# A change to a kernel

A Trainium2 kernel in Tile. Each change is traced through the code before it is run; then its result is given, and at the end why.

## The inputs

From the reference program:

~~~python
D_MODEL = 1024
BATCH = 1
SEQ = 1024
DEPTH = 1
GRID_W = 64
CTX_LEN = 256
EPS = 1e-6
F_GROUPS = 4
F_GROUP_DIM = 128
F_WIDTH = F_GROUPS * F_GROUP_DIM
DN_HEADS = 4
DN_DK = 128
DN_DV = 128
DN_WIDTH = DN_HEADS * DN_DV
DN_CONV = 3
DN_CHUNK = 64
MLA_HEADS = 8
MLA_Q_LORA = 384
MLA_KV_LORA = 256
MLA_NOPE = 64
MLA_ROPE = 32
MLA_V = 64
MLA_WIDTH = MLA_HEADS * MLA_V
ROPE_BASE = 10000.0
Q_BLOCK = 128
N_BRANCH = 3
BRANCH_WIDTH = 512
IN_WIDTHS = (F_WIDTH, F_WIDTH,
             DN_HEADS * DN_DK, DN_HEADS * DN_DK, DN_WIDTH, DN_WIDTH, 4 * DN_HEADS,
             MLA_Q_LORA, MLA_KV_LORA, MLA_ROPE, MLA_WIDTH,
             N_BRANCH * D_MODEL)
D_IN = 2 * F_WIDTH + 2 * DN_HEADS * DN_DK + 2 * DN_WIDTH + 4 * DN_HEADS + MLA_Q_LORA + MLA_KV_LORA + MLA_ROPE + MLA_WIDTH + N_BRANCH * D_MODEL
kernel_name = 'hybrid_fourier_deltanet_mla_diffusion_trunk'
_drawn_inputs = setup_inputs
def setup_inputs(seed: int = 0) -> dict:
    key = jax.random.key(seed)
    ks = jax.random.split(key, 24)
    f32 = jnp.float32
    def nrm(k, shape, fan_in):
        return jax.random.normal(k, shape, f32) * (fan_in ** -0.5)
    def gain(k, shape):
        return 1.0 + 0.02 * jax.random.normal(k, shape, f32)
    dt = jnp.exp(jax.random.uniform(ks[10], (DEPTH, 2, DN_HEADS), f32, math.log(1e-3), math.log(1e-1)))
    dn_dt_bias = dt + jnp.log(-jnp.expm1(-dt))
    dn_a_log = jnp.log(jax.random.uniform(ks[11], (DEPTH, 2, DN_HEADS), f32, 1.0, 16.0))
    return {
        'x': jax.random.normal(ks[0], (BATCH, SEQ, D_MODEL), f32),
        'c': jax.random.normal(ks[1], (BATCH, D_MODEL), f32),
        'ctx': jax.random.normal(ks[2], (BATCH, CTX_LEN, D_MODEL), f32),
        'c_ctx': jax.random.normal(ks[3], (D_MODEL,), f32),
        'w_mod': nrm(ks[4], (DEPTH, D_MODEL, 3 * D_MODEL), D_MODEL),
        'b_mod': 0.02 * jax.random.normal(ks[5], (DEPTH, 3 * D_MODEL), f32),
        'g_pre': gain(ks[6], (DEPTH, D_MODEL)),
        'g_post': gain(ks[7], (DEPTH, D_MODEL)),
        'w_in': nrm(ks[8], (DEPTH, D_MODEL, D_IN), D_MODEL),
        'f_w': nrm(ks[9], (DEPTH, F_GROUPS, F_GROUP_DIM, F_GROUP_DIM), F_GROUP_DIM),
        'dn_conv': nrm(ks[12], (DEPTH, DN_CONV, 2 * DN_HEADS * DN_DK + DN_WIDTH), DN_CONV),
        'dn_a_log': dn_a_log,
        'dn_dt_bias': dn_dt_bias,
        'dn_norm': gain(ks[13], (DEPTH, DN_DV)),
        'mla_q_norm': gain(ks[14], (DEPTH, MLA_Q_LORA)),
        'mla_w_uq': nrm(ks[15], (DEPTH, MLA_Q_LORA, MLA_HEADS * (MLA_NOPE + MLA_ROPE)), MLA_Q_LORA),
        'mla_kv_norm': gain(ks[16], (DEPTH, MLA_KV_LORA)),
        'mla_w_ukv': nrm(ks[17], (DEPTH, MLA_KV_LORA, MLA_HEADS * (MLA_NOPE + MLA_V)), MLA_KV_LORA),
        'w_branch': nrm(ks[18], (DEPTH, N_BRANCH, BRANCH_WIDTH, D_MODEL), BRANCH_WIDTH),
        'w_out': nrm(ks[19], (DEPTH, D_MODEL, D_MODEL), D_MODEL),
    }
def setup_inputs(seed=0):
    import zlib
    import numpy as np
    out = dict(_drawn_inputs(seed))
    spreads = {}
    factors = {'g_pre': 3.803, 'g_post': 5.822, 'dn_norm': 7.34, 'mla_q_norm': 8.0, 'mla_kv_norm': 8.0}
    for name, (base, spread) in spreads.items():
        noise = np.random.default_rng([zlib.crc32(name.encode()), seed]).standard_normal(out[name].shape)
        drawn = base * np.exp(spread * noise) if base else spread * noise
        out[name] = jnp.asarray(drawn.astype(out[name].dtype))
    for name, factor in factors.items():
        out[name] = (out[name] * factor).astype(out[name].dtype)
    return out
~~~

## The kernel

This version passes the check below. Parts that the changes do not touch are left out, as marked.

~~~python
from contextlib import ExitStack
import numpy as np
import concourse.bass as bass
import concourse.tile as tile
from concourse import mybir
FP32 = mybir.dt.float32
F32R = mybir.dt.float32r
AF = mybir.ActivationFunctionType
ALU = mybir.AluOpType
AX = mybir.AxisListType
PSUM = bass.MemoryType.PSUM
DRAM = bass.MemoryType.DRAM
P = 128
# ... lines 14 to 17 left out
EPS = 1e-6
H = 4
HM = 8
KR = 96
DVE_PL = ()
LAST_PL = (5, 7, 9)
# ... lines 24 to 31 stand in the diff
SH = 7
PFB, PHB = 8, 5
M_FX, M_FZ, M_Q, M_K, M_V, M_Z, M_CQ, M_CKV, M_MZ, M_G = 0, 4, 8, 12, 16, 20, 24, 27, 29, 33
M_SMALL = 57
NT_IN = 58
GROUP0 = (M_SMALL, M_K, M_K + 1, M_K + 2, M_K + 3, M_V, M_V + 1, M_V + 2, M_V + 3)
# ... lines 38 to 47 left out
MK_ID, MK_LE, MK_GE, MK_LT, MK_GT, MK_OFF, MK_DIAG = 0, 1, 2, 3, 4, 5, 8
NMK = 10
# ... lines 50 to 56 left out
def rope_const():
    rows = L // 64
    row = np.repeat(np.arange(rows, dtype=np.float32), 64)
    col = np.tile(np.arange(64, dtype=np.float32), rows)
    inv = (np.float32(10000.0) ** (-np.arange(8, dtype=np.float32) / np.float32(8))).astype(np.float32)
    ar, ac = row[:, None] * inv, col[:, None] * inv
    ang = np.concatenate([ar, ar, ac, ac], -1).astype(np.float32)
    sign = np.concatenate([-np.ones(8), np.ones(8), -np.ones(8), np.ones(8)]).astype(np.float32)
    cos = np.cos(ang).T.astype(np.float32)
    sin = (np.sin(ang) * sign).T.astype(np.float32)
# ... lines 67 to 81 left out
def cols(v, n):
    return np.ascontiguousarray(np.asarray(v).reshape(n, P).T)
PERM32 = np.concatenate([np.arange(8, 16), np.arange(0, 8), np.arange(24, 32), np.arange(16, 24)])
def prep(inp):
# ... lines 86 to 89 left out
    d["xT"] = np.ascontiguousarray(np.concatenate([x.T, f("ctx")[0].T], 1))
# ... lines 91 to 101 left out
    big = np.concatenate([w[:, o[0]:o[6]], w[:, o[7]:o[9]], w[:, o[10]:o[12]]], 1)
    kpe = w[:, o[9]:o[10]]
    small = np.concatenate([kpe, kpe[:, PERM32], w[:, o[6]:o[7]], np.zeros((1024, 48), w.dtype)], 1)
    d["win"] = np.concatenate([mtiles(big), mtiles(small)], 0)
# ... lines 106 to 116 left out
    d["mk"] = masks_const()
# ... lines 118 to 126 left out
    def tile(self, shape, dt, name, bufs=1):
        return self.of.get(name, self.rest).tile(shape, dt, name=name, bufs=bufs)
class K:
# ... lines 130 to 137 left out
    def bc(self, ap, shape):
        return ap.broadcast_to(shape)
    def split(self, raw, hi, lo):
        nc = self.nc
        if self.smode == "pool":
            nc.gpsimd.tensor_scalar(out=hi, in0=raw, scalar1=1.0, scalar2=None, op0=ALU.mult)
            nc.gpsimd.tensor_tensor(out=lo, in0=raw, in1=hi, op=ALU.subtract)
        else:
            nc.scalar.copy(out=hi, in_=raw)
            nc.gpsimd.tensor_tensor(out=lo, in0=raw, in1=hi, op=ALU.subtract)
# ... lines 148 to 162 left out
    def mm3(self, out, whi, wlo, rhi, rlo, ks, start=True, stop=True):
        nc = self.nc
        n = len(ks)
        for j, k in enumerate(ks):
# ... lines 167 to 169 left out
    def inproj_g(self, mt, ctx=False):
        hi, lo = self.wload(self.a["win"][mt], KT)
        if ctx:
            ps = self.psmm.tile([P, 512], FP32, name="mm", bufs=2)[:, 0:LC]
            self.mm3(ps, hi, lo, lambda k: self.hchi[:, k, :], lambda k: self.hclo[:, k, :], range(KT))
            yield ps
            return
        for c in range(2):
# ... lines 178 to 180 left out
            yield ps
    def inproj(self, mt, ctx=False):
        return list(self.inproj_g(mt, ctx))
    def build(self):
        with ExitStack() as es:
# ... lines 186 to 201 left out
            self.ybd = dr.tile([H, P, L], FP32, name="ybd")
            self.yad = dr.tile([H, P, L], FP32, name="yad")
# ... lines 204 to 206 left out
            self.zbd = dr.tile([H, P, L], FP32, name="zbd")
            self.tcd = dr.tile([8, P, L], FP32, name="tcd")
            self.mabd = dr.tile([8, P, L], FP32, name="mabd")
            self.kqd = dr.tile([H, 4, P, L], FP32, name="kqd")
# ... lines 211 to 213 left out
            self.keep = esk.enter_context(tc.tile_pool(name="keep", bufs=1))
            esc = ExitStack()
            hcp = esc.enter_context(tc.tile_pool(name="hcp", bufs=1, side="right"))
            self.hchi = hcp.tile([P, KT, LC], F32R, name="hchi")
            self.hclo = hcp.tile([P, KT, LC], F32R, name="hclo")
            esp = ExitStack()
            self.psmm = esp.enter_context(tc.tile_pool(name="psmm", bufs=2, space=PSUM))
# ... lines 221 to 227 stand in the diff
                    for h in range(H):
                        yield from self.lat_load(h)
                ld = loads()
                for i, _ in enumerate(self.gdn_ctx(pcs[1:5], pcs[5:9])):
                    for _ in range(FILLC[i % len(FILLC)] if i >= FC0 else 0):
                        next(ld, None)
                for _ in ld:
                    pass
            esc.close()
            with tc.tile_pool(name="fp", bufs=1, side="right", reuse_waits="tile") as self.fp:
                self.fourier()
            with ExitStack() as esg:
# ... lines 240 to 248 stand in the diff
            with tc.tile_pool(name="pre", bufs=1, side="right", reuse_waits="tile") as self.pre:
                self.merge_ab()
                esh.close()
                esq = ExitStack()
                self.kq = es.enter_context(tc.tile_pool(name="kq", bufs=1, reuse_waits="tile"))
# ... lines 254 to 259 left out
    def load_const(self):
# ... lines 261 to 265 left out
        self.mk = cp.tile([P, NMK, P], FP32, name="mk")
        nc.sync.dma_start(out=self.mk[:, 0], in_=a["mk"][:, 0])
# ... lines 268 to 283 left out
    def ipow(self, out, in_, e):
# ... lines 285 to 287 left out
        self.nc.gpsimd.tensor_tensor(out=out, in0=in_, in1=s.broadcast_to(n), op=ALU.pow)
    def prologue(self):
        nc, tc, a = self.nc, self.tc, self.a
        with ExitStack() as es:
            xp = es.enter_context(tc.tile_pool(name="xp", bufs=1, side="right"))
            xt = [xp.tile([P, LT], FP32, name=f"xt{k}") for k in range(KT)]
            sc = self.sc
            nc.scalar.activation(out=sc, in_=self.c2, func=AF.Tanh, scale=0.5)
            nc.vector.scalar_tensor_tensor(out=sc, in0=sc, scalar=1.0, in1=self.c2, op0=ALU.add, op1=ALU.mult)
            acc = xp.tile([P, LT], FP32, name="acc")
            def mod_part(s, b):
                row = self.mod_row(2 * s + b, 2, lambda: xp.tile([P, 1024], FP32, name="wm", bufs=4))
                rs = xp.tile([2, 512], FP32, name="mrow", bufs=1)
                nc.scalar.copy(out=rs, in_=row)
                ps = self.pp([P, 8]).rearrange("p (k j) -> p k j", j=2)
                for kk in range(4):
                    nc.tensor.transpose(out=ps[:, kk, :], in_=rs[:, kk * P:(kk + 1) * P],
                                        identity=self.mk[0:2, MK_ID, 0:2])
                ms = slice(8 * s + 4 * b, 8 * s + 4 * b + 4)
                nc.vector.scalar_tensor_tensor(out=self.mod[:, ms], in0=ps, scalar=0.5,
                                               in1=self.bmod[:, ms].unsqueeze(2).broadcast_to([P, 4, 2]),
                                               op0=ALU.mult, op1=ALU.add)
                if s == 1:
                    ks = slice(4 * b, 4 * b + 4)
                    nc.vector.scalar_tensor_tensor(out=self.gs[:, ks], in0=self.mod[:, ms], scalar=1.0,
                                                   in1=self.gpre[:, ks].unsqueeze(2).broadcast_to([P, 4, 2]),
# ... lines 314 to 336 left out
            for b, n in ((0, 4), (4, 4), (8, 2)):
                rp = self.g([P, n * P])
                for t in range(n):
                    dg = xp.tile([P, P], FP32, name="dg", bufs=4)
                    nc.vector.tensor_scalar(out=dg, in0=self.mk[:, MK_ID, :], scalar1=r10[:, b + t:b + t + 1], scalar2=None,
                                            op0=ALU.mult)
                    nc.tensor.matmul(rp[:, t * P:(t + 1) * P], self.ones, dg, start=True, stop=True)
                nc.scalar.copy(out=rb[:, b * P:(b + n) * P], in_=rp)
# ... lines 345 to 347 left out
            pl = [self.pp([P, 512]) for _ in range(2)]
# ... lines 349 to 352 left out
            for i in range(0, ng, 2):
                m = min(2, ng - i)
                nc.tensor.matmul(pc[i // 2][:, 0:m, :].rearrange("p a (b c) -> p (a b) c", c=P), zr,
                                 zr.unsqueeze(1).broadcast_to([P, 2 * m, P]), start=True, stop=False)
            for k in range(KT):
# ... lines 358 to 366 left out
                for j, sl, dhi, dlo in ((0, slice(0, L), self.hhi[:, k, :], self.hlo[:, k, :]),
# ... lines 368 to 370 left out
                    sh = self.mod[:, k, j:j + 1]
                    nc.scalar.activation(out=dhi, in_=hk[:, sl], func=AF.Identity, bias=sh)
                    nc.vector.scalar_tensor_tensor(out=dlo, in0=hk[:, sl], scalar=sh, in1=dhi,
                                                   op0=ALU.add, op1=ALU.subtract)
# ... lines 375 to 383 left out
            nc.sync.dma_start(out=self.mk[:, 1:], in_=a["mk"][:, 1:])
            nc.sync.dma_start(out=self.par, in_=a["par"])
            nc.sync.dma_start(out=self.rv, in_=a["rvec"][0:1, 0:16].broadcast_to([P, 16]))
# ... lines 387 to 411 left out
    def gates_ab(self, smc, sml):
        nc, gp, kp = self.nc, self.gp, self.keep
        sm = gp.tile([P, L], FP32, name="lk", bufs=2)
        smx = gp.tile([P, L], FP32, name="lk", bufs=2)
        nc.scalar.copy(out=smx[0:80, 0:LC], in_=smc[0:80])
        for c in range(2):
            nc.scalar.copy(out=sm[0:80, c * 512:(c + 1) * 512], in_=sml[c][0:80])
# ... lines 419 to 421 left out
        idn = self.mk[:, MK_ID, :]
# ... lines 423 to 426 left out
        nc.vector.tensor_tensor(out=x, in0=ab_ps[:, :, 0:8],
                                in1=self.rv[:, 8:16].unsqueeze(1).broadcast_to([P, 10, 8]), op=ALU.add)
        b = gp.tile([P, 10, 8], FP32, name="abb")
        nc.scalar.activation(out=b, in_=ab_ps[:, :, 8:16], func=AF.Exp, scale=-1.0)
        nc.vector.tensor_scalar(out=b, in0=b, scalar1=1.0, scalar2=None, op0=ALU.add)
        self.beta = kp.tile([P, 2, 10, H], FP32, name="beta")
# ... lines 433 to 436 left out
        nc.scalar.activation(out=ax, in_=ax, func=AF.Exp, scale=-1.0)
        nc.scalar.activation(out=ax, in_=ax, func=AF.Ln, bias=1.0)
        nc.vector.scalar_tensor_tensor(out=x, in0=x, scalar=0.0, in1=ax, op0=ALU.max, op1=ALU.add)
        ea = gp.tile([P, 8], FP32, name="ea")
        nc.scalar.activation(out=ea, in_=self.rv[:, 0:8], func=AF.Exp)
        nc.vector.tensor_scalar(out=ea, in0=ea, scalar1=-1.0, scalar2=None, op0=ALU.mult)
        self.gg = kp.tile([P, 2, 10, H], FP32, name="gg")
# ... lines 444 to 456 stand in the diff
            for d, g_ in enumerate((gf, gb)):
                nc.tensor.matmul(e_ps[:, row, d * 40:(d + 1) * 40], self.mk[:, mks[d], :], g_, start=True, stop=True)
        nc.tensor.matmul(e_ps[:, 2, :], self.ones, self.gg.rearrange("p d c h -> p (d c h)"), start=True, stop=True)
        self.ex = kp.tile([P, 3, 2, 10, H], FP32, name="ex")
        self.Sc = kp.tile([P, H, 2, P], FP32, name="Sc")
# ... lines 462 to 465 left out
    def t4(self, n=L):
        return self.gp.tile([P, L], FP32, name="t4", bufs=self.nb["t4"])[:, 0:n]
    def conv_part(self, p, cv, b, w):
        nc, m = self.nc, p.shape[1]
        nc.scalar.activation(out=cv[:, b:b + m], in_=p, func=AF.Copy, scale=w[:, 1:2])
# ... lines 471 to 474 left out
    def silu2(self, cv, out):
        th = self.t4()
        self.nc.scalar.activation(out=th, in_=cv, func=AF.Tanh, scale=0.5)
        self.nc.vector.scalar_tensor_tensor(out=out, in0=th, scalar=1.0, in1=cv, op0=ALU.add, op1=ALU.mult)
    def conv_silu(self, chunks, j, out):
        nc = self.nc
        cv = self.t4()
        w = self.conv[:, j, :]
        b = 512
        a = next(chunks)
# ... lines 485 to 487 left out
        yield
        p = next(chunks)
# ... lines 490 to 495 left out
    def k_rows(self, kT, al, tok, ktok, bk, beta, eD):
        nc, gp = self.nc, self.gp
        idn = self.mk[:, MK_ID, :]
        ssk = gp.tile([P, 8], FP32, name="ssk", bufs=2)
        for b in range(2):
# ... lines 501 to 503 left out
            nc.scalar.copy(out=ktok(b), in_=tp)
            sq = self.t4(512)
# ... lines 506 to 513 left out
        nc.vector.tensor_tensor(out=bk[:, 0], in0=beta, in1=rk2.unsqueeze(1).broadcast_to([P, 2, 8]), op=ALU.mult)
        nc.vector.tensor_scalar(out=bk[:, 1], in0=bk[:, 0], scalar1=-1.0, scalar2=None, op0=ALU.mult)
        nc.vector.tensor_tensor(out=bk[:, 2], in0=bk[:, 1], in1=eD, op=ALU.mult)
        return ivk
    def v_rows(self, vT, al, tok, vtok, ivk):
        nc = self.nc
        idn = self.mk[:, MK_ID, :]
        for b in range(2):
# ... lines 522 to 524 left out
            nc.vector.tensor_tensor(out=vtok(b), in0=tp, in1=ivk[:, 4 * b:4 * b + 4].unsqueeze(2).broadcast_to([P, 4, P]),
                                    op=ALU.mult)
    def lat_load(self, h):
        nc, gp = self.nc, self.gp
# ... lines 529 to 532 left out
        yield from self.conv_silu(self.inproj_g(M_K + h), 4 + h, kT)
# ... lines 534 to 537 left out
        yield
        vT = self.t4()
        yield from self.conv_silu(self.inproj_g(M_V + h), 8 + h, vT)
# ... lines 541 to 543 left out
        yield
        qT = gp.tile([P, L], FP32, name="lk", bufs=2)
        yield from self.conv_silu(self.inproj_g(M_Q + h), h, qT)
        nc.sync.dma_start(out=self.kqd[h, 1], in_=qT)
        sqq = self.t4()
# ... lines 549 to 553 left out
        yield
# ... lines 555 to 571 left out
        nc.vector.scalar_tensor_tensor(out=br, in0=ps, scalar=0.5, in1=br, op0=ALU.mult, op1=ALU.add)
        nc.sync.dma_start(out=self.gd[:, 512 * c:512 * c + 512], in_=br)
    def gdn_prep(self, kap, qap, gsl, bsl):
        nc, gp, mk = self.nc, self.gp, self.mk
        n = 4
# ... lines 577 to 610 stand in the diff
            if qap is not None:
                gq = self.pp(sh)
                for u in range(n):
                    nc.tensor.matmul(gq[:, u, :], kap(4 * hf + u), qap(4 * hf + u), start=True, stop=True)
                nc.vector.tensor_tensor(out=Qf[:, hs], in0=gq, in1=D, op=ALU.mult)
            yield
        Z16, R16 = yield from self.invert16(Y)
        yield
        Ms = []
        for hf in range(2):
            hs = slice(4 * hf, 4 * hf + 4)
            Ms.append((yield from self.invert(Y[:, hs], Z16[:, hs], R16[:, hs])))
            yield
        return [(Ms[u // 4][:, 0, u % 4, :], Ms[u // 4][:, 1, u % 4, :]) for u in range(8)], Qf
    def invert16(self, Y):
        nc, gp = self.nc, self.gp
        yd = self.dram.tile([8, 8, 16, 16], FP32, name="yd", bufs=2)
        for b in range(8):
            s = slice(16 * b, 16 * b + 16)
            nc.sync.dma_start(out=yd[b].rearrange("u r c -> r u c"), in_=Y[s, :, s])
        X = gp.tile([64, 16, 16], FP32, name="X16", bufs=1)
        nc.sync.dma_start(out=X, in_=yd.rearrange("b u r c -> (b u) r c"))
        XX = gp.tile([P, 16, 16], FP32, name="XX16", bufs=1)
        nc.vector.tensor_scalar(out=XX[0:64], in0=X, scalar1=-1.0, scalar2=None, op0=ALU.mult)
        nc.vector.tensor_scalar(out=XX[64:128].rearrange("p r c -> p c r"), in0=X, scalar1=-1.0, scalar2=None, op0=ALU.mult)
        N = gp.tile([P, 16, 16], FP32, name="N16", bufs=1)
        nc.vector.memset(N, 0.0)
        nc.vector.memset(N.rearrange("p a b -> p (a b)")[:, 0::17], 1.0)
        tmp = gp.tile([P, 16 * 16], FP32, name="tmp16", bufs=1)
        for i in range(14, -1, -1):
            m = 15 - i
            tv = tmp[:, 0:m * m].rearrange("p (j k) -> p j k", k=m)
            nc.vector.tensor_tensor(out=tv, in0=XX[:, i:i + 1, i + 1:16].broadcast_to([P, m, m]),
                                    in1=N[:, i + 1:16, i + 1:16].rearrange("p k j -> p j k"), op=ALU.mult)
            nc.vector.tensor_reduce(out=N[:, i, i + 1:16], in_=tv, axis=AX.X, op=ALU.add)
        yield
        O = gp.tile([P, 1024], FP32, name="big", bufs=1)[0:64].rearrange("p (r k c) -> p r k c", r=16, k=4)
        nc.vector.tensor_copy(out=O[:, :, 0, :], in_=N[0:64])
        nc.scalar.copy(out=O[:, :, 1, :], in_=N[64:128])
        nc.vector.tensor_copy(out=O[:, :, 2, :].rearrange("p r c -> p c r"), in_=N[64:128])
        nc.scalar.copy(out=O[:, :, 3, :].rearrange("p r c -> p c r"), in_=N[0:64])
        zd = self.dram.tile([8, 8, 16, 64], FP32, name="zd", bufs=2)
        nc.sync.dma_start(out=zd.rearrange("b u r c -> (b u) (r c)"), in_=O.rearrange("p r k c -> p (r k c)"))
        Z = gp.tile([P, 8, 4, 16], FP32, name="Z16", bufs=1)
        for b in range(8):
            nc.sync.dma_start(out=Z[16 * b:16 * b + 16].rearrange("r u k c -> r u (k c)"), in_=zd[b].rearrange("u r c -> r u c"))
        R = gp.tile([P, 8, 2, 16], FP32, name="R16", bufs=1)
        self.mix_r(Z, R, 0)
        return Z, R
    def mix_r(self, Z, R, i):
        nc = self.nc
        o, e = self.par[:, 4 * i:4 * i + 1], self.par[:, 4 * i + 1:4 * i + 2]
        Rf = R.rearrange("p a k s -> p a (k s)")
# ... lines 664 to 667 left out
    def invert(self, Y, Z, R):
        nc, gp, mk, par = self.nc, self.gp, self.mk, self.par
        n = 4
        sh = [P, n, P]
        for i, s in enumerate(LEVELS):
            o, e, no, ne = (par[:, 4 * i + j:4 * i + j + 1] for j in range(4))
            c = P // s
            off = mk[:, MK_OFF + i:MK_OFF + i + 1, :]
            Ym = gp.tile(sh, FP32, name="Ym", bufs=self.nb["Ym"])
            nc.gpsimd.tensor_tensor(out=Ym, in0=Y, in1=off.broadcast_to(sh), op=ALU.mult)
            V = self.pp([P, n, s])
            for u in range(n):
                nc.tensor.matmul(V[:, u, :], Ym[:, u, :], R[:, u, 1, :], start=True, stop=True)
            L2 = gp.tile(sh, FP32, name="L2", bufs=self.nb["Ym"])
            nc.vector.tensor_tensor(
                out=L2.rearrange("p a (c s) -> p a c s", s=s), in0=V.unsqueeze(2).broadcast_to([P, n, c, s]),
                in1=off.rearrange("p a (c s) -> p a c s", s=s).broadcast_to([P, n, c, s]), op=ALU.mult)
            last = s == 64
            AB = self.pp([P, n, 1 if last else 2, s])
            if not last:
                Vs = gp.tile([P, n * 32], FP32, name="Vs", bufs=1)[:, 0:n * s].rearrange("p (a s) -> p a s", s=s)
                nc.scalar.copy(out=Vs, in_=V)
                dg = mk[:, MK_DIAG + i:MK_DIAG + i + 1, :]
                L3 = gp.tile(sh, FP32, name="L3", bufs=1)
                nc.gpsimd.tensor_tensor(
                    out=L3.rearrange("p a (c s) -> p a c s", s=s), in0=R[:, :, 0:1, :].broadcast_to([P, n, c, s]),
                    in1=dg.rearrange("p a (c s) -> p a c s", s=s).broadcast_to([P, n, c, s]), op=ALU.mult)
            for u in range(n):
                nc.tensor.matmul(AB[:, u, 0, :], L2[:, u, :], R[:, u, 0, :], start=True, stop=True)
            if last:
                break
            for u in range(n):
                nc.tensor.matmul(AB[:, u, 1, :], L3[:, u, :], Vs[:, u, :], start=True, stop=True)
            Zn = gp.tile([P, 1024], FP32, name="big", bufs=1) if s == 32 else gp.tile([P, 512], FP32, name="Zn", bufs=1)
            Zn = Zn.rearrange("p (a k t s) -> p a k t s", a=n, k=4, t=2)
            T = gp.tile([P, 4 * n * 32], FP32, name="T", bufs=1)[:, 0:4 * n * s].rearrange(
                "p (e a k s) -> p e a k s", e=2, k=2, a=n)
            nc.scalar.activation(out=T[:, 0], in_=AB, func=AF.Copy, scale=no)
            nc.scalar.activation(out=T[:, 1], in_=AB, func=AF.Copy, scale=ne)
            zin = Z.rearrange("p a k s -> p (a k) s").unsqueeze(2)
            pm = par[:, 4 * i:4 * i + 2].rearrange("p (x t s) -> p x t s", x=1, s=1)
            nc.vector.tensor_tensor(out=Zn.rearrange("p a k t s -> p (a k) t s"), in0=zin.broadcast_to([P, 4 * n, 2, s]),
                                    in1=pm.broadcast_to([P, 4 * n, 2, s]), op=ALU.mult)
            nc.vector.tensor_tensor(out=Zn[:, :, 0:2, 1, :], in0=Zn[:, :, 0:2, 1, :], in1=T[:, 0], op=ALU.add)
            nc.vector.tensor_tensor(out=Zn[:, :, 2:4, 0, :], in0=Zn[:, :, 2:4, 0, :], in1=T[:, 1], op=ALU.add)
            Z = Zn.rearrange("p a k t s -> p a k (t s)")
            R = gp.tile([P, n, 2, 2 * s], FP32, name=f"Rn{s}", bufs=1)
            self.mix_r(Z, R, i + 1)
            yield
        M = gp.tile([P, 2, n, P], FP32, name="M", bufs=self.nb["M"])
        T = gp.tile([P, 4 * n * 32], FP32, name="T", bufs=1).rearrange("p (e a s) -> p e a s", e=2, a=n)
        nc.scalar.activation(out=T[:, 0], in_=AB[:, :, 0, :], func=AF.Copy, scale=no)
        nc.scalar.activation(out=T[:, 1], in_=AB[:, :, 0, :], func=AF.Copy, scale=ne)
        nc.vector.tensor_scalar(out=M[:, 0, :, 0:64], in0=Z[:, :, 0, :], scalar1=o, scalar2=None, op0=ALU.mult)
        nc.vector.scalar_tensor_tensor(out=M[:, 0, :, 64:128], in0=Z[:, :, 0, :], scalar=e, in1=T[:, 0],
                                       op0=ALU.mult, op1=ALU.add)
        nc.vector.scalar_tensor_tensor(out=M[:, 1, :, 0:64], in0=Z[:, :, 2, :], scalar=o, in1=T[:, 1],
                                       op0=ALU.mult, op1=ALU.add)
        nc.vector.tensor_scalar(out=M[:, 1, :, 64:128], in0=Z[:, :, 2, :], scalar1=e, scalar2=None, op0=ALU.mult)
        return M
    def gdn_step(self, st, c, S, kap, ktok, vtok, M, bkc, eg, eL, lat, last, al):
        nc, gp = self.nc, self.gp
        y = gp.tile([P, 2, P], FP32, name="y", bufs=2)
        if S is None:
            for dr in range(2):
                nc.vector.tensor_scalar(out=y[:, dr], in0=vtok(dr), scalar1=-1.0, scalar2=None, op0=ALU.mult)
        else:
            a = al([P, 2, P])
            for dr in range(2):
                nc.tensor.matmul(a[:, dr], kap(dr), S[:, dr], start=True, stop=True)
            for dr in range(2):
                nc.vector.scalar_tensor_tensor(out=y[:, dr], in0=a[:, dr], scalar=eg(dr), in1=vtok(dr),
                                               op0=ALU.mult, op1=ALU.subtract)
        w = al([P, 2, P])
        for dr in range(2):
            nc.tensor.matmul(w[:, dr], M(dr), y[:, dr], start=True, stop=True)
        if not last:
            u2 = gp.tile([P, 2, P], FP32, name="u2", bufs=2)
            for dr in range(2):
                nc.scalar.activation(out=u2[:, dr], in_=w[:, dr], func=AF.Copy, scale=bkc(2, dr))
# ... lines 748 to 750 left out
            Sn = st()
            for dr in range(2):
                if S is None:
                    nc.vector.tensor_copy(out=Sn[:, dr], in_=sp[:, dr])
                else:
                    nc.vector.scalar_tensor_tensor(out=Sn[:, dr], in0=S[:, dr], scalar=eL(dr), in1=sp[:, dr],
# ... lines 757 to 759 left out
        if lat is not None:
            qap, Qf, oacc, first, oss = lat
            u1 = gp.tile([P, 2, P], FP32, name="u1", bufs=2)
            Qm = gp.tile([P, 2, P], FP32, name="Qm", bufs=2)
            for dr, m_ in ((0, MK_LE), (1, MK_GE)):
                nc.gpsimd.tensor_tensor(out=Qm[:, dr], in0=self.mk[:, m_, :], in1=Qf[:, c[dr], :], op=ALU.mult)
                nc.scalar.activation(out=u1[:, dr], in_=w[:, dr], func=AF.Copy, scale=bkc(1, dr))
            oq = al([P, 4, P])
            for dr in range(2):
                nc.tensor.matmul(oq[:, 2 * dr], qap(dr), S[:, dr], start=True, stop=True)
                nc.tensor.matmul(oq[:, 2 * dr + 1], Qm[:, dr], u1[:, dr], start=True, stop=True)
            for dr in range(2):
                oc = oacc[:, c[dr], :]
                if first:
                    nc.scalar.activation(out=oc, in_=oq[:, 2 * dr], func=AF.Copy, scale=eg(dr))
                else:
                    nc.vector.scalar_tensor_tensor(out=oc, in0=oq[:, 2 * dr], scalar=eg(dr), in1=oc, op0=ALU.mult,
# ... lines 777 to 783 stand in the diff
        nc, gp = self.nc, self.gp
        idn = self.mk[:, MK_ID, :]
        zz = gp.tile([P, L], FP32, name="zz", bufs=1)
        nc.sync.dma_start(out=zz, in_=self.zbd[h])
        rq2 = gp.tile([P, 8], FP32, name="rqi", bufs=2)
        nc.vector.reciprocal(out=rq2, in_=self.rq2[:, h])
# ... lines 790 to 795 left out
        nc.vector.tensor_tensor(out=oacc, in0=oacc, in1=rr.unsqueeze(2).broadcast_to([P, 8, P]), op=ALU.mult)
        if YO:
            yield
# ... lines 799 to 806 left out
    def gdn_ctx(self, kps, vps):
        nc, gp, kp = self.nc, self.gp, self.keep
        self.bkl = kp.tile([P, H, 3, 2, 8], FP32, name="bkl")
        self.rq2 = kp.tile([P, H, 8], FP32, name="rq2")
        kT = gp.tile([P, H, LC], FP32, name="kTc")
        ktok = gp.tile([P, H, 2, P], FP32, name="ktokc")
        vtok = gp.tile([P, H, 2, P], FP32, name="vtokc")
        bk = gp.tile([P, 3, 2, 8], FP32, name="bkc")
# ... lines 815 to 818 left out
        vT = self.t4()
        for ps, j, out in ((kps, 4, kTf), (vps, 8, vT)):
            cv = self.t4()
            for h in range(H):
                self.conv_part(ps[h], cv, h * LC, self.conv[:, j + h, :])
            self.silu2(cv, out)
        ivk = self.k_rows(kTf, self.pp, tok, lambda b: ktok[:, :, b, :], bk,
                          self.beta[:, :, 8:10, :].rearrange("p d c h -> p d (c h)"),
# ... lines 827 to 833 stand in the diff
            for h in range(H):
                S[h] = self.gdn_step(
                    (lambda: gp.tile([P, 2, P], FP32, name="S", bufs=self.nb["S"])) if t == 0 else
                    (lambda: self.Sc[:, h]), c, S[h],
                    lambda dr: kT[:, h, c[dr] * P:(c[dr] + 1) * P], lambda dr: ktok[:, h, c[dr], :],
                    lambda dr: vtok[:, h, c[dr], :], lambda dr: M[c[dr] * 4 + h][dr],
                    lambda j, dr: bk[:, j, dr, 4 * c[dr] + h:4 * c[dr] + h + 1],
                    lambda dr: self.ex[:, 0, dr, 8 + c[dr], h:h + 1], lambda dr: self.ex[:, 2, dr, 8 + c[dr], h:h + 1],
                    None, False, self.pp)
                yield
    def gdn_lat(self):
        nc, gp = self.nc, self.gp
        def sl(c):
            return slice(c * P, (c + 1) * P)
        def prep(h):
            kT, qT, ktok, vtok = (gp.tile([P, L], FP32, name=n, bufs=b)
                                  for n, b in (("kT", 2), ("qT", 2), ("ktok", 1), ("vtok", 1)))
            for j, t in enumerate((kT, qT, ktok, vtok)):
# ... lines 852 to 858 stand in the diff
            oacc = gp.tile([P, 8, P], FP32, name="oacc", bufs=1)
            oss = gp.tile([P, 8], FP32, name="oss", bufs=2)
            S = self.Sc[:, h]
            for t in range(8):
                c = (t, 7 - t)
                S = self.gdn_step(
                    lambda: gp.tile([P, 2, P], FP32, name="S", bufs=self.nb["S"]), c, S,
                    lambda dr: kT[:, sl(c[dr])], lambda dr: ktok[:, sl(c[dr])], lambda dr: vtok[:, sl(c[dr])],
                    lambda dr: M[c[dr]][dr], lambda j, dr: bk[:, j, dr, c[dr]:c[dr] + 1],
                    lambda dr: self.ex[:, 0, dr, c[dr], h:h + 1], lambda dr: self.ex[:, 2, dr, c[dr], h:h + 1],
                    (lambda dr: qT[:, sl(c[dr])], Qf, oacc, t < 4, oss), t == 7, self.g)
                yield
            yield from self.gdn_out(h, oacc, oss)
        fill = self.fillers()
        def go(n):
            for _ in range(n):
                next(fill, None)
        def drive(p, s, fl):
            val, sd = None, s is None
            pd = p is None
            i = 0
            while not (pd and sd):
                if not sd:
                    sd = next(s, 0) == 0
                if not pd:
                    try:
                        next(p)
# ... lines 886 to 890 left out
        cur = drive(prep(0), None, FILL[0])
        for h in range(H):
            cur = drive(prep(h + 1) if h + 1 < H else None, scan(h, *cur), FILL[h + 1])
        go(1000)
    def fillers(self):
        yield from self.spill_in(M_Z, 4, self.zbd, "silu")
        yield from self.spill_in(M_CKV, 2, self.ckvd, ss=self.ssk)
        yield from self.spill_in(M_CQ, 3, self.cqd, ss=self.ssq)
        self.mla_scales()
        self.rope_k()
        yield from self.spill_in(M_MZ, 4, self.zcd, "silu")
        yield from self.spill_in(M_G + 16, 8, self.tcd, "tanh")
    def spill_in(self, m0, n, dst, mode="copy", ctx=False, ss=None):
        nc = self.nc
        for m in range(n):
            sq = []
            for c, ps in enumerate(self.inproj_g(m0 + m, ctx)):
                w = ps.shape[1]
                def stage():
                    return self.t4(w) if ctx else self.gp.tile([P, 512], FP32, name="st", bufs=self.nb["st"])
                st = stage()
                if mode == "copy":
                    nc.scalar.copy(out=st, in_=ps)
                else:
                    nc.scalar.activation(out=st, in_=ps, func=AF.Tanh, scale=0.5)
                    if mode == "silu":
                        nc.vector.scalar_tensor_tensor(out=st, in0=st, scalar=1.0, in1=ps, op0=ALU.add, op1=ALU.mult)
                if ss is not None:
# ... lines 919 to 921 left out
                nc.sync.dma_start(out=dst[m][:, b:b + w], in_=st)
                yield
            if ss is not None:
# ... lines 925 to 932 left out
        nc, gp = self.nc, self.gp
# ... lines 934 to 946 left out
    def rope_k(self):
        nc, gp = self.nc, self.gp
        def st():
            return gp.tile([P, 512], FP32, name="st", bufs=self.nb["st"])
        for b in range(0, L, 512):
            k, r, t = st(), st(), st()
# ... lines 953 to 955 left out
            nc.scalar.copy(out=t[0:32], in_=k[32:64])
            nc.gpsimd.tensor_tensor(out=t[0:32], in0=t[0:32], in1=k[0:32], op=ALU.add)
            nc.sync.dma_start(out=self.kpd[:, b:b + 512], in_=t[0:32])
    def fourier(self):
# ... lines 960 to 972 left out
        for g in range(4):
            fx = fp.tile([P, L], FP32, name="fx", bufs=2)
            for c, ps in enumerate(self.inproj(M_FX + g)):
                nc.scalar.copy(out=fx[:, c * 512:(c + 1) * 512], in_=ps)
            X = fp.tile([P, 8, 2, P], FP32, name="X", bufs=1)
            for t in range(0, 8, 2):
# ... lines 979 to 982 left out
                nc.scalar.copy(out=X[:, t:t + 2].rearrange("p t a b -> p t (a b)"), in_=ps)
# ... lines 984 to 988 left out
            ad, sb = ALU.add, ALU.subtract
# ... lines 990 to 1025 left out
            for c, z in enumerate(self.inproj(M_FZ + g)):
                zs = zz[:, c * 512:(c + 1) * 512]
                nc.scalar.activation(out=zs, in_=z, func=AF.Tanh, scale=0.5)
# ... lines 1029 to 1037 left out
    def merge_ab(self):
        nc, tc, a = self.nc, self.tc, self.a
        with ExitStack() as es:
# ... lines 1041 to 1046 left out
            for j in range(8):
                yh[j], yl[j] = (mp.tile([P, L], F32R, name=f"y{n}{j}") for n in "hl")
                st = tile4()
                nc.sync.dma_start(out=st, in_=(self.yad if j < 4 else self.ybd)[j % 4])
                nc.scalar.copy(out=yh[j], in_=st)
                nc.vector.tensor_tensor(out=yl[j], in0=st, in1=yh[j], op=ALU.subtract)
            for m in range(8):
                mg = tile4()
                for b in range(2):
                    t = tile4()
                    for c, gps in enumerate(self.inproj(M_G + 8 * b + m)):
                        nc.scalar.activation(out=t[:, c * 512:(c + 1) * 512], in_=gps, func=AF.Tanh, scale=0.5)
# ... lines 1059 to 1073 left out
    def hilo(self, src, gain, hi, lo):
        nc = self.nc
        nc.scalar.activation(out=hi, in_=src, func=AF.Copy, scale=gain)
        nc.vector.scalar_tensor_tensor(out=lo, in0=src, scalar=gain, in1=hi, op0=ALU.mult, op1=ALU.subtract)
    def ck_prep(self, tile4):
        nc, pre = self.nc, self.pre
        self.ckh, self.ckl = (pre.tile([P, 2, LT], F32R, name=n) for n in ("ckh", "ckl"))
        for k in range(2):
            for b, w in ((0, L), (L, LC)):
                st = tile4()[:, 0:w]
                nc.sync.dma_start(out=st, in_=self.ckvd[k][:, b:b + w])
                self.hilo(st, self.kvn[:, k:k + 1], self.ckh[:, k, b:b + w], self.ckl[:, k, b:b + w])
        self.wvh, self.wvl = (pre.tile([P, 2, 512], F32R, name=n) for n in ("wvh", "wvl"))
        st = tile4().rearrange("p (k c) -> p k c", k=2)
        nc.sync.dma_start(out=st, in_=self.a["wuv"])
        self.split(st, self.wvh, self.wvl)
    def qkv(self):
        nc, tc, a, qk = self.nc, self.tc, self.a, self.qk
        self.V = [p.tile([P, 10, 4, P], F32R, name=f"V{i}", bufs=1) for i, p in enumerate((self.kq, qk))]
        self.Kt = [[qk.tile([KR + 1, LT], F32R, name=f"K{par}{j}") for j in range(2)] for par in range(2)]
        dr = self.dram
# ... lines 1095 to 1097 left out
        with ExitStack() as es:
# ... lines 1099 to 1103 left out
            nc.sync.dma_start(out=rkb, in_=self.rkd.rearrange("(o t) p -> o (t p)", o=1).broadcast_to([P, LT]))
            aqb = up.tile([P, L], FP32, name="aqb")
            nc.sync.dma_start(out=aqb, in_=self.aqd.rearrange("(o t) p -> o (t p)", o=1).broadcast_to([P, L]))
# ... lines 1107 to 1109 left out
            def up_tile(wsrc, kt, rh, rl, w):
                hi, lo = self.wload(wsrc, kt)
                for c in range(0, w, 512):
                    d = min(c + 512, w)
                    ps = self.pss.tile([P, 512], FP32, name="st", bufs=3)[:, 0:d - c]
                    self.mm3(ps, hi, lo, lambda k: rh[:, k, c:d], lambda k: rl[:, k, c:d], range(kt))
                    yield c, d, ps
# ... lines 1117 to 1119 left out
            for par in range(2):
                kh, kl = self.Kt[par]
                nc.scalar.copy(out=kh[64:96, :], in_=kpe)
                nc.gpsimd.tensor_tensor(out=kl[64:96, :], in0=kpe, in1=kh[64:96, :], op=ALU.subtract)
# ... lines 1124 to 1137 left out
            def qp_tile(t):
                f, g = cst(L), cst(L)
                for i, o in enumerate((f, g)):
# ... lines 1141 to 1144 left out
            for t in range(4):
                k_tile(t)
                if t < 3:
                    st = cst(L)
                    nc.sync.dma_start(out=st, in_=self.cqd[t])
                    self.hilo(st, self.qn_g[:, t:t + 1], cqh[:, t, :], cql[:, t, :])
# ... lines 1151 to 1162 left out
            for t in range(10):
# ... lines 1164 to 1169 left out
                for g in range(2):
                    for par in range(2):
                        hi = self.V[g][:, t, par::2, 64 * par:64 * par + 64]
                        lo = self.V[g][:, t, par::2, 64 - 64 * par:128 - 64 * par]
                        nc.scalar.activation(out=hi, in_=pv[:, g, par::2, :], func=AF.Copy, scale=r)
                        nc.vector.scalar_tensor_tensor(out=lo, in0=pv[:, g, par::2, :], scalar=r, in1=hi, op0=ALU.mult,
                                                       op1=ALU.subtract)
            self.shift(0)
    def load_k(self, h):
# ... lines 1179 to 1182 left out
        nc.scalar.copy(out=kh, in_=f)
        nc.vector.tensor_tensor(out=kl, in0=f, in1=kh, op=ALU.subtract)
    def load_q(self, n):
# ... lines 1186 to 1192 left out
        nc.scalar.copy(out=qh, in_=f)
        nc.vector.tensor_tensor(out=ql, in0=f, in1=qh, op=ALU.subtract)
# ... lines 1195 to 1212 left out
    def shift(self, n):
# ... lines 1214 to 1217 left out
        for i in range(4):
            nc.tensor.transpose(out=ps[:, i * P:i * P + P], in_=m4[:, i:i + 1], identity=self.mk[:, MK_ID, :])
        nc.scalar.activation(out=self.Qt[n][0][KR:KR + 1, :], in_=ps, func=AF.Copy, scale=-1.0)
    def attend(self):
# ... lines 1222 to 1224 left out
        with ExitStack() as es:
# ... lines 1226 to 1228 left out
            def weights(n, kt):
# ... lines 1230 to 1232 left out
                ps = pss.tile([P, 512], FP32, name="st", bufs=3)
# ... lines 1234 to 1312 left out
    def final(self):
        nc, tc, a = self.nc, self.tc, self.a
        with ExitStack() as es:
            fp = es.enter_context(tc.tile_pool(name="fin", bufs=1, side="right", reuse_waits="tile"))
# ... lines 1317 to 1342 left out
            gg = fp.tile([P, L], FP32, name="gg")
# ... lines 1344 to 1385 left out
~~~

## The check

Each version is built for the chip and then run in the instruction-level simulator with its race detector on. The run must end, and the outputs must be finite and agree with the reference within bounds. A version can fail by a data race, a semaphore race, a deadlock, NaN or inf, wrong values, a read of memory that it has not written, or a refusal by the build. The simulator fills memory that was never written with NaN and refuses most reads of bytes that still belong to an earlier tile. Tile gives a tile its slot at its first write; tiles of one tag take their slots in the order in which the code first writes them, while other ready work may be reordered; a deadlock over slots is found when the kernel is built.

## Change 1, to the kernel above

~~~diff
--- before.py
+++ after.py
@@ -24,8 +24,9 @@
 WB = (2, 3)
 YR, YO = 0, 1
 XB, XD = 6, 0
+RACT, BACT = (0, 1), ()
 FILLC, FC0 = (2,), 0
-FILL = ((1,), (1, 0, 1), (1, 0, 1), (1, 0, 1), (1,))
+FILL = ((0,), (0,), (0,), (0,), (0,))
 F2 = 8
 PEAKS = (2, 2, 2, 2, 2, 0, 0, 0, 0, 0)
 LAG = 4
@@ -221,7 +222,7 @@
             self.psg = esp.enter_context(tc.tile_pool(name="psg", bufs=3, space=PSUM))
             small_l, pcs = self.prologue()
             with tc.tile_pool(name="gpc", bufs=1, side="right", reuse_waits="tile") as self.gp:
-                self.nb = {"t4": 4, "R": 2, "Rr": 2, "Ym": 1, "M": 2, "S": 4}
+                self.nb = {"t4": 4, "R": 2, "Ym": 1, "M": 2, "S": 4}
                 self.gates_ab(pcs[0], small_l)
                 def loads():
                     yield from self.spill_in(M_CKV, 2, self.ckvd, ctx=True, ss=self.ssk)
@@ -240,9 +241,9 @@
                 ga, gb, gc = (esg.enter_context(tc.tile_pool(name=n, bufs=1, side="right", reuse_waits="tile"))
                               for n in ("gla", "glb", "glc"))
                 self.gp = Pools([(ga, ("kT", "qT", "ktok", "vtok", "oacc")),
-                                 (gb, ("R", "Rr", "D", "Y", "X16", "XX16", "N16", "tmp16", "big", "Z16", "R16", "Ym", "L2", "Vs",
+                                 (gb, ("R", "D", "Y", "X16", "XX16", "N16", "tmp16", "big", "Z16", "R16", "Ym", "L2", "Vs",
                                        "L3", "Zn", "T", "Rn16", "Rn32"))], gc)
-                self.nb = {"R": 2, "Rr": 2, "Ym": 1, "M": 4, "S": 2, "st": 4}
+                self.nb = {"R": 2, "Ym": 1, "M": 4, "S": 2, "st": 4}
                 self.gdn_lat()
             esp.close()
             esk.close()
@@ -444,13 +445,6 @@
         nc.vector.tensor_tensor(out=self.gg.rearrange("p d c h -> p c d h"), in0=x.rearrange("p c (d h) -> p c d h", d=2),
                                 in1=ea.rearrange("p (o d h) -> p o d h", o=1, d=2).broadcast_to([P, 10, 2, H]),
                                 op=ALU.mult)
-        self.ggl = kp.tile([P, 2, 10, H], FP32, name="ggl")
-        gh = gp.tile([P, 2, 10, H], F32R, name="ggh")
-        nc.vector.tensor_copy(out=gh, in_=self.gg)
-        nc.vector.tensor_tensor(out=self.ggl, in0=self.gg, in1=gh, op=ALU.subtract)
-        self.mkr = kp.tile([P, 2, P], F32R, name="mkr")
-        for j, m in enumerate((MK_GT, MK_LT)):
-            nc.scalar.copy(out=self.mkr[:, j, :], in_=self.mk[:, m, :])
         e_ps = self.pp([P, 3, 80])
         gf, gb = (self.gg[:, d].rearrange("p c h -> p (c h)") for d in range(2))
         for row, mks in ((0, (MK_LE, MK_GE)), (1, (MK_GT, MK_LT))):
@@ -577,34 +571,32 @@
         sh = [P, n, P]
         def mb(i):
             return mk[:, i:i + 1, :].broadcast_to(sh)
-        def msc(m_, col):
+        def msc(m_, col, act):
             r = gp.tile(sh, FP32, name="R", bufs=self.nb["R"])
-            nc.gpsimd.tensor_tensor(out=r, in0=mb(m_), in1=col.unsqueeze(2).broadcast_to(sh), op=ALU.mult)
+            if act:
+                for u in range(n):
+                    nc.scalar.activation(out=r[:, u, :], in_=mk[:, m_, :], func=AF.Copy, scale=col[:, u:u + 1])
+            else:
+                nc.gpsimd.tensor_tensor(out=r, in0=mb(m_), in1=col.unsqueeze(2).broadcast_to(sh), op=ALU.mult)
             return r
         Y = gp.tile([P, 8, P], FP32, name="Y", bufs=1)
         Qf = gp.tile([P, 8, P], FP32, name="Qf", bufs=2) if qap is not None else None
         for hf in range(2):
             hs = slice(4 * hf, 4 * hf + 4)
+            rs = [msc(m_r, gsl(hf, dr), dr in RACT) for dr, m_r in enumerate((MK_LE, MK_GE))]
+            if YR:
+                yield
             diff = self.pp(sh)
-            for dr, (m_l, m_r) in enumerate(((0, MK_LE), (1, MK_GE))):
-                for j in range(2):
-                    r = gp.tile(sh, F32R, name="Rr", bufs=self.nb["Rr"]) if qap is not None else \
-                        gp.tile([P, 512], F32R, name="T", bufs=1).rearrange("p (a b) -> p a b", a=n)
-                    col = gsl(j, hf, dr)
-                    if j == 0:
-                        nc.gpsimd.tensor_tensor(out=r, in0=mb(m_r), in1=col.unsqueeze(2).broadcast_to(sh), op=ALU.mult)
-                    else:
-                        for u in range(n):
-                            nc.scalar.activation(out=r[:, u, :], in_=mk[:, m_r, :], func=AF.Copy, scale=col[:, u:u + 1])
-                    nc.tensor.matmul(diff, self.mkr[:, m_l, :], r, start=dr + j == 0, stop=dr + j == 2)
+            for dr, m_l in enumerate((MK_GT, MK_LT)):
+                nc.tensor.matmul(diff, mk[:, m_l, :], rs[dr], start=dr == 0, stop=dr == 1)
             D = gp.tile(sh, FP32, name="D", bufs=1)
             nc.scalar.activation(out=D, in_=diff, func=AF.Exp)
             gr = self.pp(sh)
             for u in range(n):
                 ks = kap(4 * hf + u)
                 nc.tensor.matmul(gr[:, u, :], ks, ks, start=True, stop=True)
-            b0 = msc(MK_LT, bsl(hf, 0))
-            b1 = msc(MK_GT, bsl(hf, 1))
+            b0 = msc(MK_LT, bsl(hf, 0), 0 in BACT)
+            b1 = msc(MK_GT, bsl(hf, 1), 1 in BACT)
             nc.gpsimd.tensor_tensor(out=b0, in0=b0, in1=b1, op=ALU.add)
             nc.gpsimd.tensor_tensor(out=b0, in0=b0, in1=D, op=ALU.mult)
             nc.vector.tensor_tensor(out=Y[:, hs], in0=gr, in1=b0, op=ALU.mult)
@@ -777,7 +769,7 @@
                                                    op1=ALU.add)
                 nc.vector.tensor_tensor(out=oc, in0=oq[:, 2 * dr + 1], in1=oc, op=ALU.add)
                 if not first:
-                    jk = gp.tile([P, P], FP32, name="jk", bufs=1)
+                    jk = gp.tile([P, P], FP32, name="jk", bufs=2)
                     nc.scalar.activation(out=jk, in_=oc, func=AF.Square, accum_out=oss[:, c[dr]:c[dr] + 1])
         return Sn
     def gdn_out(self, h, oacc, r):
@@ -827,7 +819,7 @@
                           self.ex[:, 1, :, 8:10, :].rearrange("p d c h -> p d (c h)"))
         self.v_rows(vT, self.pp, tok, lambda b: vtok[:, :, b, :], ivk)
         M, _ = yield from self.gdn_prep(lambda u: kT[:, u % 4, (u // 4) * P:(u // 4 + 1) * P], None,
-                             lambda j, hf, dr: (self.gg, self.ggl)[j][:, dr, 8 + hf, :], lambda hf, dr: bk[:, 0, dr, 4 * hf:4 * hf + 4])
+                             lambda hf, dr: self.gg[:, dr, 8 + hf, :], lambda hf, dr: bk[:, 0, dr, 4 * hf:4 * hf + 4])
         S = [None] * H
         for t in range(2):
             c = (t, 1 - t)
@@ -852,7 +844,7 @@
                 nc.sync.dma_start(out=t, in_=self.kqd[h, j])
             bk = self.bkl[:, h]
             M, Qf = yield from self.gdn_prep(lambda u: kT[:, sl(u)], lambda u: qT[:, sl(u)],
-                                  lambda j, hf, dr: (self.gg, self.ggl)[j][:, dr, 4 * hf:4 * hf + 4, h],
+                                  lambda hf, dr: self.gg[:, dr, 4 * hf:4 * hf + 4, h],
                                   lambda hf, dr: bk[:, 0, dr, 4 * hf:4 * hf + 4])
             return kT, qT, ktok, vtok, bk, M, Qf
         def scan(h, kT, qT, ktok, vtok, bk, M, Qf):
~~~

### Trace

1. The hunks in order.
 - Constants: `RACT, BACT = (0, 1), ()` is new. `FILL` turns from five tuples holding ones into five times `(0,)`.
 - Context phase: `self.nb` loses `"Rr"`.
 - Latent phase: the `Pools` name list and `self.nb` lose `"Rr"`.
 - `gates_ab`: `ggl`, `ggh` and `mkr` disappear, with four engine instructions.
 - `gdn_prep`: `msc` takes an `act` flag. The four F32R matmuls into `diff` become two FP32 matmuls from tag `R`, with the mask taken straight from `mk`.
 - `gdn_step`: `jk` goes from one buffer to two.
 - `gdn_ctx` and `prep`: the `gsl` lambda loses its index `j`.

2. Removed names. Do any printed lines still use `ggl`, `mkr`, `ggh` or `nb["Rr"]`? `ggl` was read only in the two lambdas, both rewritten to `self.gg`. `mkr` was read only in the old `diff` matmul. `nb["Rr"]` was read only in the old allocation of `r`. The old context path borrowed tag `T` as an F32R tile; tag `T` is still allocated in `invert`, so the tag survives. No printed use is left.

3. Call signatures. `msc(m_r, gsl(hf, dr), dr in RACT)` calls `lambda hf, dr: self.gg[:, dr, 8 + hf, :]`, which gives [P, 4] in the context phase. In the latent phase `self.gg[:, dr, 4*hf:4*hf+4, h]` gives [P, 4] with a step of 4 elements. `col[:, u:u + 1]` is [P, 1], legal as an activation scale. `BACT` is empty, so both `b0` and `b1` take the GpSimd branch on SBUF operands. All of these forms are legal.

4. Operands of the new matmul. `mk[:, m_l, :]` is [128, 128] FP32 and `rs[dr]` is [128, 4, 128] FP32, so 512 output columns make 2048 bytes, one PSUM bank. Dtypes agree on both sides. `start=dr == 0` covers the whole bank, and `stop=dr == 1` ends the group, with no other group opened between the two in that tile. The Trainium skill's PSUM page says that a first matmul with `first_mm` clears the bits over the bank and later ones accumulate, so the sum is right. The value is MK_GT^T times (MK_LE·g) plus MK_LT^T times (MK_GE·g). The old `mkr` was filled from `(MK_GT, MK_LT)` in the same order, with its indices 0 and 1, so the mathematics is unchanged.

5. Slots of tag `R`. Could two slots be too few? For hf=0, `rs[0]` takes slot 0 and `rs[1]` slot 1. Both matmuls read them. Then `b0` needs a slot and is released `rs[0]` after the first matmul, and `b1` follows `rs[1]` after the second. Those matmuls need only `rs`, `mk` and a `pp` tile, none of which depend on `b0`. For hf=1, `rs[0]` waits for the add that reads `b1`, and `rs[1]` for `b0`'s last reader, the multiply into `Y`. Neither needs a later tile of tag `R`. `YR` is 0, so no yield falls between. The cycle does not exist.

6. Space. Removed from `keep`: `ggl` (320 bytes) and `mkr` (1024 bytes). The two `Rr` slots of 2048 bytes go as well. `jk` adds 512 bytes. The total shrinks.

7. `jk` with two buffers. Each is written by an activation whose output nobody else reads; `accum_out` goes to distinct columns `c[dr]` of `oss`. That closes.

8. `FILL`. Who consumes it? `drive(prep(0), None, FILL[0])` and `drive(..., FILL[h + 1])`, with `go(n)` advancing `fill` n steps. The lines that apply `fl` inside `drive`, 886 to 890, are left out. Printed are the counter `i = 0`, the parameter `fl`, and `go`, whose only argument is a step count. In the context phase the sibling `FILLC[i % len(FILLC)]` is used as a count of `next(ld, None)`. With `fl = (0,)` any count taken from it is 0, and `range(0)` advances nothing.

9. What rides on `fill`? `fillers` starts with `yield from self.spill_in(M_Z, 4, self.zbd, "silu")`. It is a generator, so nothing in it executes until the first `next`. `spill_in` issues `nc.sync.dma_start(out=dst[m][:, b:b + w], in_=st)`, for m = 0..3 and two chunks each: 8 steps write `zbd[0..3]`. Among the printed lines this is the only writer of `zbd`.

10. Who reads `zbd`, and when? `gdn_out(h, ...)` has `nc.sync.dma_start(out=zz, in_=self.zbd[h])`, reached through `yield from self.gdn_out(h, oacc, oss)` at the end of `scan(h)`.

11. The old run, by hand. `prep(0)` yields once per `hf` (2), once in `invert16`, once after it, then for each half twice inside `invert` (levels 16 and 32, since level 64 breaks) and once after: 2+1+1+6 = 10. With `FILL[0] = (1,)` ten or so filler steps were taken before `scan(0)`, and the 8 steps of `M_Z` were among them. So `zbd` was fully written ahead of the first read, and the old code was sound by this margin.

12. The new run, by hand. `drive(prep(0), None, (0,))`: ten trips, 0 filler steps. `drive(prep(1), scan(0), (0,))`: `scan(0)` runs t = 0..7 with a yield each, then enters `gdn_out(0)`, which loads `zz` from `zbd[0]`; filler steps so far 0. The same happens for h = 1, 2 and 3. Only then does `go(1000)` run the fillers: 8 steps for `M_Z`, 4 for `M_CKV`, 6, then 8 and 16. All four reads of `zbd` stand in the code before any write of it.

13. Could something order the write first all the same? Tile derives dependencies from the order in which instructions are traced. A read traced first makes the later write a write-after-read, so the write waits for the read, the opposite of what is needed. Could `loads()` have written `zbd`? It spills `M_CKV` into `ckvd` and runs `lat_load`, whose printed lines write `kqd`. The remaining lines of `lat_load` and those of `gates_ab` are left out; no printed line there names `zbd`, while `fillers` spills the complete `M_Z` range for it, which would be redundant otherwise. Nothing closes the suspicion.

14. The consequence. `zbd` is a DRAM tile with nothing in it when `zz` is loaded. The simulator fills such memory with NaN and treats its use as a read of unwritten memory. `zz` feeds the gated output of every head. The remaining `spill_in` destinations of the fillers (`ckvd`, `cqd`, `zcd`, `tcd`) have no reader in the printed lines of the head loop, so they are only delayed.

15. Weighing. The rewritten decay computation closes on shapes, slots, dtypes and space. The zeroed `FILL` leaves `gdn_out(0)` reading `zbd[0]` before its only printed writer exists, on every schedule. The forecast is a read of memory never written; a NaN report or a build refusal of a tile with no first write are the less likely forms of the same fault. The residual doubt is the hidden body of `drive`.

Verdict before the run: it reads memory that it has not written, or goes out of bounds (chance of passing: 7 in 100).

### Result

The version produced NaN or inf.

~~~text
NonfiniteError: zbd_93 has 131072 nan elements, 100%
~~~

## Trying a fix

Step 12 found it: no filler step precedes the loads of `zz`. `zbd_93` is `zbd`, and 131072 is 128 × 1024, one slice `zbd[h]`, wholly unwritten. Eight filler steps must precede `scan`; `go(8)` supplies them, keeping the zero `FILL`.

~~~diff
--- before.py
+++ after.py
@@ -881,4 +881,5 @@
                 i += 1
             return val
+        go(8)
         cur = drive(prep(0), None, FILL[0])
         for h in range(H):
~~~

Four tiles of `M_Z` with two chunks each give eight yields, and each yield follows its DMA, so `go(8)` writes all of `zbd` before `gdn_out` reads it. The other fillers still run in `go(1000)`. No tile is added. The `st` slots are used earlier and are released by DMAs that need nothing later. The remaining risk is a second fault hidden by the NaN, or a hidden line with another reader of a filler's output. Chance of passing: 88 in 100.

The patched version passed the check.

The run confirms that storing `zbd` ahead of the head loop cures the fault; the patched version was not run on a chip. "Eight filler steps must precede `scan`" is too strict: two before the load in `gdn_out(0)` would serve head 0, and the others could follow. `FILL` stays zero, but these eight steps can no longer be interleaved in trace order with `prep(0)` or a scan. The zero count in `drive` rested on left-out lines.

## Why change 1 failed

The deciding rules are that a generator runs only when it is advanced, from the code, and that a load traced before the write cannot be served by it. The ones in the old `FILL` likely protected these loads, by advancing `fill` during `prep(0)`. A chip would be harmed too: the load would fetch whatever the DRAM scratch held, and the later write would not mend it (not run).

The trace in hindsight. The forecast was right on the fault, though the report came as NaN. Steps 8 to 12 decided it. Step 14 expected the use to be treated as "a read of unwritten memory", but the check raised NonfiniteError. Step 15 called a NaN report one of the "less likely forms", and it is the one that came. The filler counts 8, 8 and 16 hold; the 4 and the 6 count the printed yields alone, since what `spill_in` does where `ss` is given is left out. Step 12 gives `drive(prep(0), ...)` ten trips, but ten yields make eleven passes, as the last `next(p)` only ends the generator; with a zero count this changes nothing. Step 8 rested on the left-out lines of `drive`, step 11 on those and the unprinted `LEVELS`, and step 13 on the left-out lines of `lat_load` and `gates_ab`. The failing run settles that nothing hidden wrote the reported slice first, and the patched version passed with the decay computation of steps 2 to 7 in place.

To carry over. When a change alters how often a work generator is advanced, count the steps taken before each reader of what it writes, since here the only printed `zbd` stores lay inside it.
